# A change to a kernel

A Trainium2 kernel in raw Bass. Each change is traced through the code before it is run; then its result is given, and at the end why.

## The inputs

From the reference program:

~~~python
D_MODEL = 1024
BATCH = 1
SEQ = 256
DEPTH = 2
N_EVEN = (DEPTH + 1) // 2
N_ODD = DEPTH // 2
MLSTM_HEADS = 4
MLSTM_HEAD_DIM = 128
MLSTM_W = MLSTM_HEADS * MLSTM_HEAD_DIM
MLSTM_CHUNK = 128
CONV_K = 4
NSA_HEADS = 8
NSA_GROUPS = 2
NSA_HPG = NSA_HEADS // NSA_GROUPS
NSA_HEAD_DIM = 64
NSA_W = NSA_HEADS * NSA_HEAD_DIM
NSA_KV_W = NSA_GROUPS * NSA_HEAD_DIM
CMP_LEN = 32
CMP_STRIDE = 16
CMP_HIDDEN = 128
SEL_BLOCK = 64
SEL_TOPK = 16
WINDOW = 512
Q_BLOCK = 128
ROPE_THETA = 500000.0
ROPE_DIM = NSA_HEAD_DIM // 4
EVEN_MIX_W = MLSTM_W + NSA_W
MLSTM_SPLITS = (MLSTM_W,) * 5 + (MLSTM_HEADS, MLSTM_HEADS)
NSA_SPLITS = (NSA_W,) + (NSA_KV_W,) * 6 + (3 * NSA_HEADS, NSA_W)
MLSTM_COLS = sum(MLSTM_SPLITS)
NSA_COLS = sum(NSA_SPLITS)
EVEN_IN_COLS = MLSTM_COLS + NSA_COLS
HGRN_HEADS = 8
HGRN_HEAD_DIM = 128
HGRN_W = HGRN_HEADS * HGRN_HEAD_DIM
HGRN_CHUNK = 64
ODD_IN_COLS = 4 * HGRN_W
EPS = 1e-6
NEG = -1e30
DEPTH_2 = 1
N_META = 16
BLOCK = 128
HEAD_DIM = 64
D_FF = 2816
def setup_inputs(seed=0):
    out = dict(first_inputs(seed))
    for name, value in second_inputs(seed + 1).items():
        if name != "x":
            out[name + "_2"] = value
    return out
def setup_inputs(seed=0):
    import zlib
    import numpy as np
    out = dict(_drawn_inputs(seed))
    spreads = {}
    factors = {'mlstm_conv_b': 8.0,
     'mlstm_head_norm': 8.0,
     'nsa_q_norm': 8.0,
     'nsa_k_norm': 8.0,
     'cmp_k_pos': 8.0,
     'cmp_v_pos': 3.322,
     'hgrn_head_norm': 4.989,
     'ffn1_norm_2': 7.26,
     'mix_norm_2': 4.452,
     'rwkv_w_up_2': 4.806,
     'rwkv_k_k_2': 200.0,
     'rwkv_k_a_2': 3.846,
     'rwkv_lnx_w_2': 195.586,
     'rwkv_lnx_b_2': 194.794,
     'ffn2_norm_2': 27.916,
     'final_norm_2': 22.902}
    for name, (base, spread) in spreads.items():
        noise = np.random.default_rng([zlib.crc32(name.encode()), seed]).standard_normal(out[name].shape)
        drawn = base * np.exp(spread * noise) if base else spread * noise
        out[name] = __import__('jax').numpy.asarray(drawn.astype(out[name].dtype))
    for name, factor in factors.items():
        out[name] = (out[name] * factor).astype(out[name].dtype)
    return out
~~~

## The kernel

This version passes the check below. Parts that the changes do not touch are left out, as marked.

~~~python
from contextlib import ExitStack
import numpy as np
import concourse.bass as bass
from concourse import mybir
F32 = mybir.dt.float32
F32R = mybir.dt.float32r
BF16 = mybir.dt.bfloat16
U32 = mybir.dt.uint32
ALU = mybir.AluOpType
ACT = mybir.ActivationFunctionType
AX = mybir.AxisListType
P = 128
D = 1024
KT = D // P
# ... lines 15 to 23 left out
SLOTS = 4
# ... lines 25 to 39 left out
U_EO = U_E + E_UNITS + C_UNITS
U_H = U_EO + KT
U_HO = U_H + H_UNITS
# ... lines 43 to 49 left out
H_F, H_Q, H_Z0, H_IV, H_Z1 = 0, 8, 16, 17, 25
# ... lines 51 to 151 left out
def pack(i):
# ... lines 153 to 251 left out
    x_in = np.concatenate([meta_t, x_t], 2)
    return {"stream": stream, "vec": vec, "row": row, "mat": mat, "cst": constants(),
            "x": np.ascontiguousarray(x_in, np.float32)}
# ... lines 255 to 274 left out
def used_by(g):
    if G_E <= g < G_E + E_UNITS:
        return even_unit(g - G_E) + 1
    for g0, u0, n in ((G_EO, U_EO, KT), (G_H, U_H, H_UNITS), (G_HO, U_HO, KT),
# ... lines 279 to 284 left out
def program(nc, stream, vec_d, row_d, mat_d, cst_d, x_d, out_d):
    with ExitStack() as ctx:
# ... lines 287 to 289 left out
        def S(name):
            for engine, names in ONCE.items():
                if name in names:
                    name = engine + "_once"
            if name not in sems:
                sems[name] = ctx.enter_context(nc.semaphore(name))
            return sems[name]
# ... lines 297 to 300 left out
        ring = sb("ring", [P, SLOTS, KT * P])
        whi = sb("whi", [P, SLOTS, KT * P], F32R)
        wlo = sb("wlo", [P, SLOTS, KT * P], F32R)
        aH = sb("aH", [P, KT, TT], F32R)
        aL = sb("aL", [P, KT, TT], F32R)
        xT = sb("xT", [P, KT, TT])
# ... lines 307 to 362 left out
        early = ExitStack()
        fF = sb("fF", [P, 8, T], at=early)
        early.close()
        hA = sb("hA", [P, 8, 2, P], at=hg)
        fK = sb("fK", [P, 8, T], at=hg)
        fQ = sb("fQ", [P, 8, T], at=hg)
        fZ = mixT[:, :, TM:TT]
        fC = flat_sq
        ivt = sb("ivt", [P, 2, D], at=hg)
        dif = sb("dif", [P, 2, 8 * T], at=hg)
        qkl = sb("qkl", [P, 2, 8 * T], at=hg)
        lbs = sb("lbs", [P, 6, 8], at=hg)
        hX = sb("hX", [P, 8, P], at=hg)
        hg.close()
        b1.close()
        ff = ExitStack()
        fact = sb("fact", [P, 2, TT], at=ff)
        fH = sb("fH", [P, FT, TT], F32R, at=ff)
        fL = sb("fL", [P, FT, TT], F32R, at=ff)
        fth = sb("fth", [P, 4, TT], at=ff)
        fhalf = sb("fhalf", [P, TT], at=ff)
        ff.close()
        mx = ExitStack()
        pr = sb("pr", [P, 14, 1 + TT], at=mx)
        pA = sb("pA", [P, 4, TT], at=mx)
        pK = sb("pK", [P, 4, TT], at=mx)
        pT = sb("pT", [P, 4, TT], at=mx)
        yT = sb("yT", [P, 4, TT], at=mx)
        eL = sb("eL", [P, 4, 5], at=mx)
        state = sb("state", [P, 2, 4, 64], at=mx)
        AR = hT[:].rearrange("p (m w) t -> p m w t", w=2)
        BK = sq[:].rearrange("p (m w) t -> p m w t", w=2)
        att = ExitStack()
        pC = sb("pC", [P, 4, TT], at=att)
        pD = sb("pD", [P, 4, TT], at=att)
        sbq = sb("sbq", [P, 4, TT], at=att)
        sbk = sb("sbk", [P, 4, 3 * P], at=att)
        sbv = sb("sbv", [P, 4, 3 * P], at=att)
        sbvt = sb("sbvt", [P, 3, 512], at=att)
        zl = sb("zl", [P, 2, 432], at=att)
        zp = sb("zp", [P, 2, 432], at=att)
        zA = sb("zA", [P, 2, 432], at=att)
        pS = sb("pS", [P, 4, 1 + TT], at=att)
        att.close()
        rw = ExitStack()
        rA = sb("rA", [P, 17, 192], at=rw)
        rN0 = sb("rN0", [P, 17, 64], at=rw)
        rGI = sb("rGI", [P, 2, 17, 64], at=rw)
        rN = sb("rN", [P, 2, 17, 64], at=rw)
        rX = sb("rX", [P, 17, 64], at=rw)
        rWA = sb("rWA", [P, 17, P], at=rw)
        rUM = rWA
        tokv = sb("tokv", [P, 17, 64], at=rw)
        tokb = rN[:].rearrange("p w q t -> p (w q t)")[:, 0:2048].rearrange("p (w g) -> p w g", w=2)
        phi = sb("phi", [P, 3, 4, 64], at=rw)
        rR = rN0[:].rearrange("p q t -> p (q t)").rearrange("p (j t) -> p j t", j=4)
        rw.close()
        tail = pT[:].rearrange("p a b -> p (a b)")
        tailA = tail[:, 0:128].rearrange("p (w t) -> p w t", w=2)
        tailB = tail[:, 128:256].rearrange("p (w t) -> p w t", w=2)
        tailV = tail[:, 256:320]
        mx.close()
        def V(name, i=0):
            return vec[:, VEC[name] + i:VEC[name] + i + 1]
        def C(name, n=P, rows=P):
            at = CST[name]
            return cst[0:rows, at:at + n] if at < CST1 else cst1[0:rows, at - CST1:at - CST1 + n]
        def mid(ap, n):
            return ap.unsqueeze(1).broadcast_to([ap.shape[0], n, ap.shape[-1]])
        def end(ap, n):
            return ap.unsqueeze(2).broadcast_to([ap.shape[0], ap.shape[1], n])
        def in_order(eng, own):
            n = {}
            def step(ins, sem=own):
                key = next((e for e, names in ONCE.items() if sem in names), sem)
                n[key] = n.get(key, 0) + 1
                assert key == sem or once(sem)[1] == n[key], sem
                ins.then_inc(S(sem), 1)
                eng.wait_ge(S(sem), n[key])
            return step, n
# ... lines 443 to 449 stand in the diff
                sp.dma_start(ring[:, s, :], stream[s]).then_inc(S(f"w_ready{s}"), 16)
            sp.dma_start(row[:], row_d.broadcast_to([P, NROW])).then_inc(S("consts_in"), 16)
            sp.dma_start(cst[:, 2 * P:], cst_d[:, 2 * P:CST1]).then_inc(S("consts_in"), 16)
            sp.dma_start(cst1[:], cst_d[:, CST1:NCST]).then_inc(S("consts_in"), 16)
            sp.dma_start(mat[:], mat_d).then_inc(S("consts_in"), 16)
            rounds = N_UNITS // SLOTS
            with sp.Fori(1, rounds) as it:
                for s in range(SLOTS):
                    sp.wait_ge(S("w_split"), it * SLOTS + (s + 1 - SLOTS))
                    sp.dma_start(ring[:, s, :], stream[it * SLOTS + s]).then_inc(S(f"w_ready{s}"), 16)
            for u in range(rounds * SLOTS, N_UNITS):
                sp.wait_ge(S("w_split"), u - SLOTS + 1)
                sp.dma_start(ring[:, u % SLOTS, :], stream[u]).then_inc(S(f"w_ready{u % SLOTS}"), 16)
            sp.wait_ge(S("norm_h"), len(NORMS) * KT)
            sp.dma_start(out_d, hT[:, :, TM:TT]).then_inc(S("out_done"), 16)
            sp.wait_ge(S("out_done"), 16)
        @block.gpsimd
        def _(pool):
            def low(s, u):
                pool.wait_ge(S("w_high"), u + 1)
                nc.gpsimd.tensor_tensor(wlo[:, s, :], ring[:, s, :], whi[:, s, :].bitcast(F32),
                                        ALU.subtract).then_inc(S("w_split"), 1)
            def lows(u0, u1):
                r0, r1 = -(-u0 // SLOTS), u1 // SLOTS
                for u in range(u0, r0 * SLOTS):
                    low(u % SLOTS, u)
                if r1 > r0:
                    with pool.Fori(r0, r1) as it:
                        for s in range(SLOTS):
                            low(s, it * SLOTS + s)
                for u in range(r1 * SLOTS, u1):
                    low(u % SLOTS, u)
            def decays(lev):
                b = (LEVELS + (P,))[lev - 1]
                n = 8 * T // (2 * b)
                cv = fC.rearrange("p (n w) -> p n w", w=2 * b)
                d = dif[:, (lev - 1) % 2, :].rearrange("p (n w) -> p n w", w=2 * b)
                if lev >= 3:
                    pool.wait_ge(S("lev_qk"), 2 * lev - 2)
                if lev < 8:
                    nc.gpsimd.tensor_tensor(d, cv, cv[:, :, b - 1:b].broadcast_to([P, n, 2 * b]), ALU.subtract).then_inc(S("lev_d"), 1)
                else:
                    nc.gpsimd.tensor_tensor(d[:, :, 0:b], cv[:, :, 0:b], cv[:, :, b - 1:b].broadcast_to([P, n, b]),
                                            ALU.subtract).then_inc(S("lev_d"), 1)
                    nc.gpsimd.tensor_copy(d[:, :, b:], cv[:, :, b:]).then_inc(S("lev_d"), 1)
            def inverse_starts():
                one = C("istack", 64).unsqueeze(1).broadcast_to([P, 17, 64])
                pool.wait_ge(S("bk_ready"), 2)
                pool.wait_ge(S("sb_out"), 4)
                for i in range(2):
                    nc.gpsimd.tensor_copy(rGI[:, i], one).then_inc(S("r_fill"), 1)
                for li in range(5):
                    if li == 0:
                        pool.wait_ge(S("r_n0"), 2)
                        pool.wait_ge(S("r_n0t"), 1)
                    if li >= 2:
                        pool.wait_ge(S("r_x"), level_count(li - 2, len(groups_at(RW_LEVELS[li - 2])) - 1))
# ... lines 507 to 513 stand in the diff
            decays(2)
            lows(U_HO, U_HO + SLOTS)
            for lev in range(3, 9):
                decays(lev)
            lows(U_HO + SLOTS, U_PO + SLOTS)
            inverse_starts()
            lows(U_PO + SLOTS, N_UNITS)
        @block.tensor
        def _(pe):
            def mm(out, lhsT, rhs, start=True, stop=True):
                return nc.tensor.matmul(out, lhsT, rhs, start=start, stop=stop, skip_group_check=True)
            def mm3(out, l_high, l_low, r_high, r_low, start, stop):
                mm(out, l_high, r_high, start, False)
                mm(out, l_high, r_low, False, False)
                return mm(out, l_low, r_high, False, stop)
            def weights(u):
                pe.wait_ge(S("w_split"), u + 1)
                return [w[:, u % SLOTS, :].rearrange("p (k n) -> p k n", n=P) for w in (whi, wlo)]
            def bank(g):
                if g >= MM_BANKS:
                    who = OWNER[g - MM_BANKS]
                    pe.wait_ge(S("drained_" + who), drained(who, g - MM_BANKS))
                return g % MM_BANKS
            def feature_tile(u, g, t0, ready):
                (wh, wl), b = weights(u), bank(g)
                for k in range(KT):
                    pe.wait_ge(S(ready[0]), ready[1] + k + 1)
                    m = mm3(ps[:, b, 0:TT - t0], wh[:, k, :], wl[:, k, :], aH[:, k, t0:TT], aL[:, k, t0:TT],
                            k == 0, k == KT - 1)
                m.then_inc(S("w_used"), 1)
            def feature_pair(u, g, t0, ready):
                parts = [weights(u + j) + [bank(g + j)] for j in range(2)]
                for k in range(KT):
                    pe.wait_ge(S(ready[0]), ready[1] + k + 1)
                    for wh, wl, b in parts:
                        m = mm3(ps[:, b, 0:TT - t0], wh[:, k, :], wl[:, k, :], aH[:, k, t0:TT], aL[:, k, t0:TT],
                                k == 0, k == KT - 1)
                        if k == KT - 1:
                            m.then_inc(S("w_used"), 1)
            def token_pair(u, g, ready):
                pe.wait_ge(S("w_split"), u + 2)
                assert u % SLOTS + 1 < SLOTS
                b = bank(g + 1)
                wh, wl = [w[:, u % SLOTS:u % SLOTS + 2, :] for w in (whi, wlo)]
                for tt in range(2):
                    for k in range(KT):
                        pe.wait_ge(S(ready[0]), ready[1] + k + 1)
                        tok, at = slice(TM + tt * P, TM + tt * P + P), slice(k * P, (k + 1) * P)
                        m = mm3(ps[:, b, tt * T:(tt + 1) * T], aH[:, k, tok], aL[:, k, tok],
                                wh[:, :, at], wl[:, :, at], k == 0, k == KT - 1)
                m.then_inc(S("w_used"), 2)
            def filler(n):
                for _ in range(n):
                    mm(ps[:, 6, 0:432], C("ones"), cst[:, 0:432])
            def norm(tag, n):
                i = NORMS.index(tag)
                if i == 0:
                    pe.wait_ge(S("early_in"), 32)
                else:
                    filler(1)
                pe.wait_ge(S("norm_sum"), (KT - 2) * (i + 1))
                mm(ps[:, 7, 0:n], C("ones"), sq[:, 0, 0:n], True, False)
                pe.wait_ge(S("norm_sq"), KT * (i + 1))
                mm(ps[:, 7, 0:n], C("ones"), sq[:, KT - 1, 0:n], False, True).then_inc(S("norm_ss"), 1)
                if i and tag != "final":
                    filler(3)
            def even_in():
                ready = ("norm_h", 0)
                between = {13: queries_ss, 15: queries_rot, 17: doubled, C_AFTER - 1: compress, 23: transposed,
                           24: second_layer, 26: kc_ss, 28: kc_rot, 30: forget_sums, 32: gate_rows}
                feature_pair(U_E, G_E, TM, ready)
                for j in range(2, E_UNITS):
                    if j in (E_VSW, E_V, E_V + 2):
                        token_pair(even_unit(j), G_E + j, ready)
                    elif E_OWNER[j] == "a":
                        feature_tile(even_unit(j), G_E + j, TM, ready)
                    if j in between:
                        between[j]()
            def queries_ss():
                pe.wait_ge(S("consts_in"), 64)
# ... lines 594 to 755 left out
            def hgrn_in():
                ready = ("norm_h", KT)
                feature_pair(U_H, G_H, TM, ready)
                for j in range(2, H_UNITS):
                    if H_OWNER[j] == "a":
                        feature_tile(U_H + j, G_H + j, TM, ready)
                    elif (j - H_IV) % 2 == 0:
                        token_pair(U_H + j, G_H + j, ready)
# ... lines 764 to 804 left out
            def ffn(tag, u0, g0, first):
                d0 = drained("v", g0 - 1)
                def gate_up(it, f4):
                    for j in range(2 * f4, 2 * f4 + 2):
                        pe.wait_ge(S("w_split"), it * 8 + (u0 + j + 1))
                        pe.wait_ge(S("drained_v"), it * 8 + (d0 + j - 3))
                        s = (u0 + j) % SLOTS
                        for k in range(KT):
                            at = slice(k * P, (k + 1) * P)
                            m = mm3(ps[:, (g0 + j) % MM_BANKS, 0:TT], whi[:, s, at], wlo[:, s, at], aH[:, k, :], aL[:, k, :],
# ... lines 815 to 1059 left out
                    for j in whole:
                        for a in range(2):
                            m = mm(ps[halves[a], (0, 1, 5, 4, 0)[c], j * n:(j + 1) * n], state[halves[a], c % 2, j, :],
                                   rR[halves[a], j, start:start + n])
                    m.then_inc(S("r_ys"), 1)
                def advanced(c):
                    pe.wait_ge(S("r_state"), c)
                    pe.wait_ge(S("r_phic"), c)
                    for j in whole:
                        for a in range(2):
                            m = mm(ps[halves[a], chunk_bank(c), 256 + j * 64:256 + j * 64 + 64], phi[halves[a], c - 1, j, :],
                                   state[halves[a], c % 2, j, :], False, True)
                    m.then_inc(S("r_s"), 1)
                outputs(0)
                advanced(1)
                outputs(1)
                carried(1)
                advanced(2)
                tail_outputs()
                carried(2)
                advanced(3)
                carried(3)
                pe.wait_ge(S("r_state"), 4)
                carried(4)
                pe.wait_ge(S("y_done"), 1)
                for j in range(4):
                    m = mm(ps[:, j, 0:TT], C("blk"), yT[:, j, :])
                m.then_inc(S("gn_mean"), 1)
                pe.wait_ge(*once("bonus_in"))
                for j in range(4):
                    m = mm(ps[:, 4 + j, 0:TT], C("blk"), pK[:, j, :])
                m.then_inc(S("bonus"), 1)
                pe.wait_ge(*once("gn_sq"))
                for j in range(4):
                    m = mm(ps[:, j, 0:TT], C("blk"), pT[:, j, :])
                m.then_inc(S("gn_var"), 1)
                pe.wait_ge(*once("bonus_out"))
                for j in range(4):
                    m = mm(ps[:, 4 + j, 0:TT], mat[:, MAT["gup"] + j * P:MAT["gup"] + (j + 1) * P], pr[:, 13, 1:1 + TT])
                m.then_inc(S("g_out"), 1)
                pe.wait_ge(*once("gn_rs"))
            norm("norm0", T)
            even_in()
            mlstm()
            attention()
            project(U_EO, G_EO, 0, TM)
            norm("norm1", T)
            hgrn_in()
            hgrn()
            project(U_HO, G_HO, 1, TM)
            norm("ffn1", TT)
            ffn("ffn1", U_F1, G_F1, 0)
            norm("mix", TT)
            mixer_in()
            rwkv()
            project(U_PO, G_PO, 2, 0)
            norm("ffn2", TT)
            ffn("ffn2", U_F2, G_F2, FT)
            norm("final", TT)
        @block.scalar
        def _(act):
            step, act_n = in_order(act, "act_step")
            def func(out, in_, f, sem="act_step", **kw):
                step(nc.scalar.activation(out, in_, f, **kw), sem)
            LOG_EXP = "natural_log_exp_and_others"
            def square(tag, k, c0, n):
                if tag != "norm0":
                    act.wait_ge(S(before_norm[tag][0]), before_norm[tag][1] + k + 1)
                func(sq[:, k, 0:n], xT[:, k, c0:c0 + n], ACT.Square, "norm_sq")
            def norm(tag, n):
                act.wait_ge(S("norm_ss"), NORMS.index(tag) + 1)
                func(rstd[:, 0:n], ps[:, 7, 0:n], ACT.Ln, scale=1.0 / D, bias=eps[:, 0:1])
                func(rstd[:, 0:n], rstd[:, 0:n], ACT.Exp, "norm_rstd", scale=-0.5)
                if tag != "final":
                    for k in range(KT):
                        act.wait_ge(S("norm_x"), NORMS.index(tag) * KT + k + 1)
                        func(aH[:, k, TT - n:TT], hT[:, k, TT - n:TT], ACT.Copy, "norm_hi")
            def mix_high(ready, seen, tiles, c0):
                for i, k in enumerate(tiles):
                    act.wait_ge(S(ready), seen + i + 1)
# ... lines 1140 to 1147 stand in the diff
                act.wait_ge(S("setup"), 4)
                act.wait_ge(S("early_in"), 32)
                norm("norm0", T)
                for u in range(2, SLOTS):
                    high(u)
            def squares_behind(tag, u0, n_units, g0, c0, n):
                nc.scalar.preload_act_table_set(LOG_EXP)
                k = 0
                for u in range(u0, u0 + n_units):
                    ahead(u)
                    while k < KT and used_by(g0 + k) <= u:
                        square(tag, k, c0, n)
                        k += 1
                for k in range(k, KT):
                    square(tag, k, c0, n)
                norm(tag, n)
            def ahead(u, it=0):
                if u + SLOTS >= N_UNITS:
                    return
                v = u + SLOTS
                act.wait_ge(S("w_used"), it * 8 + (u + 1))
                high(v, it)
            def high(v, it=0):
                act.wait_ge(S(f"w_ready{v % SLOTS}"), it * (8 // SLOTS * 16) + 16 * (v // SLOTS + 1))
                nc.scalar.activation(whi[:, v % SLOTS, :], ring[:, v % SLOTS, :], ACT.Copy).then_inc(S("w_high"), 1)
            def ahead_of(u0, n):
                for u in range(u0, u0 + n):
                    ahead(u)
            before_norm = {"norm1": ("drained_v", drained("v", G_EO - 1)), "ffn1": ("drained_v", drained("v", G_HO - 1)),
                           "mix": ("drained_v", drained("v", G_F1 + GU_UNITS - 1)), "ffn2": ("drained_v", drained("v", G_PO - 1)),
                           "final": ("drained_v", drained("v", G_F2 + GU_UNITS - 1))}
            def drain(g, out, width=T, bias=None, rows=P):
                act.wait_ge(S("w_used"), used_by(g))
                kw = {"bias": bias} if bias is not None else {}
                func(out, ps[0:rows, g % MM_BANKS, 0:width], ACT.Identity, "drained_a", **kw)
            def even_in():
                dst = {E_KC: kcvc[:, 0, :], E_KC + 1: kcvc[:, 1, :], E_SMALL: smallT[:]}
                for j in range(6):
                    dst[E_NQK + j] = nqk[:, j, :]
                for j in range(8):
                    dst[E_QK + j] = qkpre[:, j, 3:3 + T]
                    dst[E_OZ + j] = oz[:, j, :]
                for j in range(4):
                    dst[E_NZ + j] = nz[:, j, :]
                between = {7: queries_sq, 13: queries_rs, C_AFTER - 1: hidden, 23: by_feature, 24: second_layer,
                           26: kc_rs, 28: forget_log, 31: silu}
                for j in range(E_UNITS):
                    if E_OWNER[j] == "a":
                        drain(G_E + j, dst[j], bias=V("ev_b", j))
                    ahead(even_unit(j))
                    if j in between:
                        between[j]()
            def queries_sq():
                func(rs[:], nqk[:], ACT.Square, "nqk_sq")
            def queries_rs():
                act.wait_ge(*once("nqk_ss"))
                for j, b in enumerate((4, 5, 7)):
                    func(rs[:, 2 * j:2 * j + 2, :], ps[:, b, :].rearrange("p (a b) -> p a b", a=2), ACT.Ln, scale=1.0 / 64, bias=eps[:, 0:1])
                func(rs[:], rs[:], ACT.Exp, "nqk_rs", scale=-0.5)
            def hidden():
                ahead_of(U_C, C_UNITS)
                act.wait_ge(*once("hx_x"))
                func(hx[:, 1, :], hx[:, 0, :], ACT.Square, "hx_sq")
                act.wait_ge(*once("hx_arg"))
                func(hx[:, 2, :], hx[:, 1, :], ACT.Tanh, "hx_th", scale=0.7978845608028654)
            def by_feature():
                act.wait_ge(*once("hx_t"))
                func(hf[:, :, 0:2 * NCMP], ps[:, 6, 320:384].rearrange("p (k n) -> p k n", k=2)[:, :, 0:2 * NCMP], ACT.Copy, "hx_f")
            def second_layer():
                act.wait_ge(*once("w2_done"))
                func(vct[:], ps[0:NCMP, 6, 128:256], ACT.Copy)
                func(kct[:, 0, :], ps[:, 6, 64:64 + NCMP], ACT.Copy)
                func(kct[:, 1, :], kct[:, 0, :], ACT.Square, "kc_sq")
            def kc_rs():
                act.wait_ge(*once("kc_ss"))
                func(kct[:, 3, :], ps[:, 6, 256:256 + NCMP], ACT.Ln, scale=1.0 / 64, bias=eps[:, 0:1])
                func(kct[:, 3, :], kct[:, 3, :], ACT.Exp, "kc_rs", scale=-0.5)
            def forget_log():
                act.wait_ge(S("fgate"), 2)
                func(gl[:, 1, :], gl[:, 0, :], ACT.Abs)
# ... lines 1228 to 1283 left out
            def hgrn_in():
                act.wait_ge(*once("lb_arg"))
                func(lbs[:, 0, :], lbs[:, 0, :], ACT.Tanh, "lb_th", scale=0.5)
                for j in range(H_UNITS):
# ... lines 1288 to 1290 left out
                    ahead(U_H + j)
# ... lines 1292 to 1404 left out
                        act.wait_ge(S("sb_av"), m + 1)
                        func(mixT[:, m, :], ps[:, 7, 0:TT], ACT.Copy, "sb_out")
                    if j in between:
                        between[j]()
            def rwkv():
                pair = lambda p: slice(8 * p, 8 * p + 8)
                by_head = lambda b: ps[:, b, :].rearrange("p (h j) -> p h j", j=64)
                for p in range(2):
                    act.wait_ge(S("r_ab"), 2)
                    func(rN0[:, pair(p), :], ps[:, 6:8, p * 256:(p + 1) * 256].rearrange("p a (j t) -> p a j t", j=4), ACT.Copy, "r_n0")
                for i, (out, b) in enumerate(((rWA[:, pair(0), 64:128], 3), (tokv[:, pair(0), :], 5),
                                              (rWA[:, pair(1), 64:128], 4), (tokv[:, pair(1), :], 6))):
                    act.wait_ge(S("r_tok"), i + 1)
                    func(out, by_head(b), ACT.Copy, "r_tokc")
                act.wait_ge(S("r_tok"), 5)
                func(rWA[:, 16, 64:128], ps[:, 7, 0:64], ACT.Copy)
                func(tokv[:, 16, :], ps[:, 7, 64:128], ACT.Copy, "r_tokc")
                for g, b in ((0, 3), (1, 4)):
                    act.wait_ge(S("r_w"), g + 1)
                    func(rWA[:, pair(g), 0:64], by_head(b), ACT.Copy, "r_wc")
                act.wait_ge(S("r_w"), 3)
                func(rWA[:, 16, 0:64], ps[:, 5, 0:64], ACT.Copy, "r_wc")
                for li, b in enumerate(RW_LEVELS):
                    for g in groups_at(b):
                        q0, n = RW_GROUPS[g]
                        act.wait_ge(S("r_x"), level_count(li, g))
                        func(rX[:, q0:q0 + n, :], ps[:, (0, 1, 7)[g], 0:64 * n].rearrange("p (q t) -> p q t", q=n), ACT.Copy, "r_xc")
                for g, b in ((0, 0), (1, 4)):
                    act.wait_ge(S("r_u"), g + 1)
                    func(rUM[:, pair(g), :].rearrange("p (b h) t -> p b h t", b=2),
                         ps[:, b:b + 2, :].rearrange("p b (h t) -> p b h t", h=4), ACT.Copy, "r_uc")
                act.wait_ge(S("r_u"), 3)
                func(rUM[:, 16, :], ps[:, 7, 0:P], ACT.Copy, "r_uc")
                for p in range(2):
                    act.wait_ge(S("r_r"), p + 1)
                    for e in range(2):
                        at = 128 * p + 64 * e
                        func(yT[:, :, at:at + 64], ps[:, 4 * p + e, 256:512].rearrange("p (j t) -> p j t", j=4), ACT.Copy,
                             "r_y0c" if e else "act_step")
                act.wait_ge(S("r_r"), 3)
                func(yT[:, :, 256:TT], ps[:, 0, 64:128].rearrange("p (j t) -> p j t", j=4), ACT.Copy, "r_y0c")
                act.wait_ge(S("gn_d"), 4)
                func(pT[:], yT[:], ACT.Square, "gn_sq")
                act.wait_ge(*once("gn_var"))
                nc.scalar.preload_act_table_set(LOG_EXP)
                func(pT[:], ps[:, 0:4, 0:TT], ACT.Ln, scale=1.0 / 64, bias=eps[:, 1:2])
                func(pT[:], pT[:], ACT.Exp, "gn_rs", scale=-0.5)
                mix_high("mix_x", 4 + KT, range(4, KT), 0)
            norm0()
            even_in()
            mlstm()
            attention()
            squares_behind("norm1", U_EO, KT, G_EO, TM, T)
            hgrn_in()
            hgrn()
            squares_behind("ffn1", U_HO, KT, G_HO, 0, TT)
            ffn(U_F1, G_F1, 0)
            squares_behind("mix", U_F1 + GU_UNITS, DN_UNITS, G_F1 + GU_UNITS, 0, TT)
            mixer_in()
            rwkv()
            squares_behind("ffn2", U_PO, KT, G_PO, 0, TT)
            ffn(U_F2, G_F2, FT)
            squares_behind("final", U_F2 + GU_UNITS, DN_UNITS, G_F2 + GU_UNITS, 0, TT)
        @block.vector
        def _(dve):
            step, dve_n = in_order(dve, "dve_step")
            def tt(out, a, b, op, sem="dve_step"):
                step(nc.vector.tensor_tensor(out, a, b, op), sem)
            def ts(out, a, s1, s2, op0, op1=None, sem="dve_step"):
                if op1 is None:
                    step(nc.vector.tensor_scalar(out, a, s1, s2, op0), sem)
                else:
                    step(nc.vector.tensor_scalar(out, a, s1, s2, op0, op1), sem)
            def stt(out, a, s, b, op0, op1, sem="dve_step"):
                step(nc.vector.scalar_tensor_tensor(out=out, in0=a, scalar=s, in1=b, op0=op0, op1=op1), sem)
            def add_square(tag, k, n):
                dve.wait_ge(S("norm_sq"), NORMS.index(tag) * KT + k + 1)
                tt(sq[:, 0, 0:n], sq[:, 0, 0:n], sq[:, k, 0:n], ALU.add, "norm_sum")
            def norm(tag, c0, n, w):
                i = NORMS.index(tag) * KT
# ... lines 1485 to 1490 stand in the diff
                split = tag != "final"
                for j in range(KT + 2):
                    if j < KT:
                        nc.vector.scalar_tensor_tensor(out=hT[:, j, c0:c0 + n], in0=xT[:, j, c0:c0 + n], scalar=V(w, j),
                                                       in1=rstd[:, 0:n], op0=ALU.mult, op1=ALU.mult)\
                            .then_inc(S("norm_x" if split else "norm_h"), 1)
                    if split and j >= 2:
                        k = j - 2
                        dve.wait_ge(S("norm_hi"), i + k + 1)
                        nc.vector.tensor_tensor(aL[:, k, c0:c0 + n], hT[:, k, c0:c0 + n], aH[:, k, c0:c0 + n].bitcast(F32),
                                                ALU.subtract).then_inc(S("norm_h"), 1)
                dve.wait_ge(S("norm_h"), i + KT)
            def mix_low(n, k, c0):
                dve.wait_ge(S("mix_hi"), n)
                tt(aL[:, k, c0:TT], mixT[:, k, c0:TT], aH[:, k, c0:TT].bitcast(F32), ALU.subtract, "mix_split")
            def mix_split(k, c0):
                step(nc.vector.tensor_copy(aH[:, k, c0:TT], mixT[:, k, c0:TT]))
                tt(aL[:, k, c0:TT], mixT[:, k, c0:TT], aH[:, k, c0:TT].bitcast(F32), ALU.subtract, "mix_split")
            def setup():
                for j, v in enumerate((EPS, LNX_EPS, 1.0, 10 * float(np.log(2.0)))):
                    step(nc.vector.memset(eps[:, j:j + 1], v), "setup")
                step(nc.vector.memset(qkpre[:, :, 0:3], 0.0), "setup")
            def masks():
                dve.wait_ge(S("consts_in"), 64)
                step(nc.vector.tensor_copy(ident_bf[:], C("ident")), "setup")
                ts(before_bf[:], C("gt"), BIG, None, ALU.mult, sem="setup")
                ts(notyet_bf[:], C("nge"), BIG, None, ALU.mult, sem="setup")
                ts(later_bf[:], C("nge"), 1.0, -BIG, ALU.add, ALU.mult, sem="setup")
                ts(vec[:, VEC["nmu"]:VEC["nmu"] + 14], vec[:, VEC["mu"]:VEC["mu"] + 14], -1.0, 1.0, ALU.mult, ALU.add, sem="setup")
                ts(vec[:, VEC["w0"]:VEC["w0"] + 8], vec[:, VEC["w0"]:VEC["w0"] + 8], 0.5, None, ALU.mult, sem="setup")
                ts(vec[:, VEC["mnorm"]:VEC["mnorm"] + 4], vec[:, VEC["mnorm"]:VEC["mnorm"] + 4], 0.25, None, ALU.mult, sem="setup")
                ts(vec[:, VEC["hnorm"]:VEC["hnorm"] + 8], vec[:, VEC["hnorm"]:VEC["hnorm"] + 8], 0.5, None, ALU.mult, sem="setup")
                ts(vec[:, VEC["nqk"]:VEC["nqk"] + 4], vec[:, VEC["nqk"]:VEC["nqk"] + 4], 0.125, None, ALU.mult, sem="setup")
            def drain_pair(g, outs, off):
                dve.wait_ge(S("w_used"), used_by(g + 1))
                for j, out in enumerate(outs):
                    src = ps[:, (g + 1) % MM_BANKS, :].rearrange("p (t u n) -> p t u n", t=2, u=2)[:, :, j, :]
                    tt(out, src, mid(row[:, off + j * P:off + (j + 1) * P], 2), ALU.add, "drained_v")
            def convolved(j):
                dve.wait_ge(S("drained_a"), drained("a", G_E + E_QK + j))
                c = lambda tap: V("conv_w", 4 * j + tap)
                ts(qk[:, j, :], qkpre[:, j, 0:T], c(0), V("conv_b", j), ALU.mult, ALU.add)
                for tap in range(1, 4):
                    stt(qk[:, j, :], qkpre[:, j, tap:tap + T], c(tap), qk[:, j, :], ALU.mult, ALU.add,
                        "conv" if tap == 3 else "dve_step")
            def even_in():
                drain_pair(G_E + E_VSW, [vsw[:, 0], vsw[:, 1]], ROW["vs"])
                for j in range(3):
                    convolved(j)
                dve.wait_ge(*once("nqk_rs"))
                for j in range(6):
                    stt(nqk[:, j, :], nqk[:, j, :], V("nqk", j), rs[:, j, :], ALU.mult, ALU.mult, "nqk_n")
                for j in range(3, 5):
                    convolved(j)
                dve.wait_ge(*once("nqk_rot"))
                for j, b in enumerate((4, 5, 7)):
                    tt(rs[:, 2 * j:2 * j + 2, :], ps[:, b, :].rearrange("p (a b) -> p a b", a=2), mid(C("sin", T), 2), ALU.mult, "rope_done")
                tt(nqk[:], nqk[:], mid(C("cos", T), 6), ALU.mult)
                tt(nqk[:], nqk[:], rs[:], ALU.add, "rope_done")
                for j in range(5, 8):
                    convolved(j)
                compress()
                for j in (0, 2):
                    drain_pair(G_E + E_V + j, [vtok[:, :, (j + i) * P:(j + i + 1) * P] for i in range(2)], ROW["v"] + j * P)
                hidden()
                dve.wait_ge(*once("small_t"))
                step(nc.vector.tensor_copy(small[:], ps[:, 5, 0:64].rearrange("p (t n) -> p t n", t=2)))
                for j in range(2):
                    tt(gl[:, 0, 4 * j:4 * j + 4], small[:, j, 4:8], row[:, ROW["fbias"]:ROW["fbias"] + 4], ALU.add, "fgate")
                dve.wait_ge(*once("kc_rs"))
                stt(kct[:, 2, :], kct[:, 0, :], V("kcn"), kct[:, 3, :], ALU.mult, ALU.mult, "kc_n")
                dve.wait_ge(*once("log1p"))
                stt(gl[:, 3, :], gl[:, 0, :], 0.0, gl[:, 2, :], ALU.min, ALU.subtract, "logf")
                dve.wait_ge(*once("kc_rot"))
                tt(kct[:, 0, :], ps[:, 6, 288:288 + NCMP], C("sinc", NCMP), ALU.mult)
                tt(kct[:, 3, :], kct[:, 2, :], C("cosc", NCMP), ALU.mult)
                tt(kct[:, 3, :], kct[:, 3, :], kct[:, 0, :], ALU.add, "kc_ready")
            def compress():
                dve.wait_ge(*once("dup_done"))
                for kind in range(2):
# ... lines 1571 to 1580 left out
                tt(xcL[:], xc[:], xcH[:].bitcast(F32), ALU.subtract, "xc_ready")
# ... lines 1582 to 1590 left out
            def mlstm():
                dve.wait_ge(*once("bcum"))
                step(nc.vector.tensor_copy(gl[:, 4, :], ps[:, 4, 0:8]), "gate_cols")
                tt(gl[:, 5, :].rearrange("p (a b) -> p a b", a=2), small[:, :, 0:4], gl[:, 4, :].rearrange("p (a b) -> p a b", a=2),
                   ALU.subtract, "gate_cols")
# ... lines 1596 to 1629 left out
            def attention():
# ... lines 1631 to 1636 left out
                tt(pc[:], pc[:], end(cs[:, 0, :], NCMP), ALU.subtract, "cmp_sub")
# ... lines 1638 to 1678 left out
            def residual(tag, g0, c0, scale=1.0):
                for m in range(KT):
# ... lines 1681 to 1683 left out
                    stt(xT[:, m, c0:TT], ps[:, (g0 + m) % MM_BANKS, 0:TT - c0], scale, xT[:, m, c0:TT], ALU.mult, ALU.add, "drained_v")
            def hgrn_in():
                lb = lambda j: lbs[:, j, :]
                l0, l1 = vec[:, VEC["lb0"]:VEC["lb0"] + 8], vec[:, VEC["lb1"]:VEC["lb1"] + 8]
                tt(lb(0), l0, l1, ALU.subtract, "lb_arg")
# ... lines 1689 to 1709 left out
                for j in range(0, 8, 2):
                    drain_pair(G_H + H_IV + j, [ivt[:, :, (j + i) * P:(j + i + 1) * P] for i in range(2)], ROW["iv"] + j * P)
# ... lines 1712 to 1753 left out
            def ffn(u0, g0, first):
                d0 = drained("v", g0 - 1)
                def pair(it, f4, f):
# ... lines 1757 to 1769 left out
                    nc.vector.tensor_tensor(fL[:, f, :], prod, fH[:, f, :].bitcast(F32),
                                            ALU.subtract).then_inc(S("ffn_split"), 1)
# ... lines 1772 to 1780 left out
            def mixer_in():
# ... lines 1782 to 1795 left out
                def keys():
                    dve.wait_ge(*once("kk_rs"))
                    tt(pK[:], pK[:], pT[:], ALU.mult)
                    for j in range(4):
                        ts(pT[:, j, :], pA[:, j, :], 1.0, V("k_a", j), ALU.subtract, ALU.mult)
# ... lines 1801 to 1807 left out
                def exclusive():
                    tt(pD[:], pC[:], pD[:], ALU.subtract, "cum_x")
# ... lines 1810 to 1960 left out
~~~

## The check

Each version is built for the chip and then run in the instruction-level simulator with its race detector on. The run must end, and the outputs must be finite and agree with the reference within bounds. A version can fail by a data race, a semaphore race, a deadlock, NaN or inf, wrong values, a read of memory that it has not written, or a refusal by the build. The simulator fills memory that was never written with NaN and refuses most reads of bytes that still belong to an earlier tile.

## Change 1, to the kernel above

~~~diff
--- before.py
+++ after.py
@@ -443,7 +443,8 @@
         block = ctx.enter_context(nc.Block())
         @block.sync
         def _(sp):
-            sp.dma_start(xT[:], x_d).then_inc(S("x_in"), 16)
+            for k in range(0, KT, 2):
+                sp.dma_start(xT[:, k:k + 2, :], x_d[:, k:k + 2, :]).then_inc(S("x_in"), 16)
             sp.dma_start(vec[:], vec_d).then_inc(S("early_in"), 16)
             sp.dma_start(cst[:, 0:2 * P], cst_d[:, 0:2 * P]).then_inc(S("early_in"), 16)
             for s in range(SLOTS):
@@ -507,7 +508,8 @@
                     m = C("rlev", 6 * 64)[:, (li + 1) * 64:(li + 2) * 64]
                     nc.gpsimd.tensor_tensor(rN[:, li % 2], rN0[:], m.unsqueeze(1).broadcast_to([P, 17, 64]),
                                             ALU.mult).then_inc(S("r_n"), 1)
-            lows(0, U_H + H_IV + 6)
+            pool.wait_ge(S("w_split"), 2)
+            lows(2, U_H + H_IV + 6)
             pool.wait_ge(*once("q_ready"))
             decays(1)
             lows(U_H + H_IV + 6, U_HO)
@@ -1140,8 +1142,8 @@
                     func(aH[:, k, c0:TT], mixT[:, k, c0:TT], ACT.Copy, "mix_hi")
             def norm0():
                 nc.scalar.preload_act_table_set(LOG_EXP)
-                act.wait_ge(S("x_in"), 16)
                 for k in range(KT):
+                    act.wait_ge(S("x_in"), 16 * (k // 2 + 1))
                     square("norm0", k, TM, T)
                 for u in range(2):
                     high(u)
@@ -1485,6 +1487,9 @@
                 if tag == "norm0":
                     for k in range(1, KT - 1):
                         add_square(tag, k, n)
+                    for u in range(2):
+                        dve.wait_ge(S("w_high"), u + 1)
+                        tt(wlo[:, u, :], ring[:, u, :], whi[:, u, :].bitcast(F32), ALU.subtract, "w_split")
                 dve.wait_ge(S("norm_rstd"), NORMS.index(tag) + 1)
                 if tag == "norm0":
                     dve.wait_ge(S("early_in"), 32)
~~~

### Trace

1. The hunks, in order.
 - Sync queue: one DMA of `xT[:]` on `x_in` becomes four, `xT[:, k:k + 2, :]` for k = 0, 2, 4, 6. Each adds 16 to `x_in`, 64 in all.
 - GpSimd: `lows(0, ...)` becomes a wait for `w_split` 2 and `lows(2, ...)`.
 - ScalarE `norm0`: the single `x_in` 16 wait becomes `16 * (k // 2 + 1)` before each square.
 - VectorE `norm`, tag "norm0": two subtractions write `wlo[:, 0:2]` and increment `w_split`, after the six `add_square` calls.

2. Shapes. `xT` is [P, 8, TT]. The slices 0:2, 2:4, 4:6 and 6:8 cover it once, with no overlap. Both DMA sides take the same slice, and partitions stay in dim 0. Nothing is left unloaded.

3. VectorE operands. `tt(wlo[:, u, :], ring[:, u, :], whi[:, u, :].bitcast(F32), ALU.subtract, "w_split")` has the form and memories of the GpSimd `low`: SBUF only, all operands starting at partition 0. `ring` slots 0 and 1 come from the sync DMAs on `w_ready0` and `w_ready1`. `high(u)` waits for those before writing `whi` and raising `w_high`, and VectorE waits for `w_high` at u + 1. So both sources are written first.

4. Can two engines incrementing `w_split` confuse a wait? `step` uses key "w_split": VectorE increments and waits for 1, then increments and waits for 2. GpSimd runs `pool.wait_ge(S("w_split"), 2)` before its first increment, so values 1 and 2 come only from VectorE and 3 onward only from GpSimd. Consumers waiting for u + 1 see units in order. This closes on that GpSimd wait.

5. `lows(2, ...)` by hand: r0 = -(-2 // 4) = 1, so `range(2, 4)` does units 2 and 3 (slots 2, 3, `w_high` 3, 4). The loop then starts at it = 1 with unit 4, slot 0. No unit is done twice. The sync refill of slot 0 at it = 1 waits for `w_split` 1, after VectorE's read of `ring` slot 0; slot 1 waits for 2, likewise.

6. Does VectorE block in a cycle? Its `add_square` calls for k = 1..6 need `norm_sq` 2..7 from ScalarE. They give `norm_sum` 6, which TensorE wants as (KT - 2) * 1 = 6. VectorE then waits for `w_high` 1 and 2. ScalarE issues `high(0)` and `high(1)` right after its eight squares, before its waits for `setup`, `early_in` and `norm_ss`. Those highs need only the sync DMAs, and the first four ring DMAs have no `w_split` wait in the lines shown. No cycle forms. The start of `norm` and VectorE's closing call order are left out, but nothing printed turns this around.

7. Now `x_in`. The four DMAs are issued back to back from the sync queue, `for k in range(0, KT, 2): sp.dma_start(...).then_inc(S("x_in"), 16)`, with no wait between them, so all four can be in flight. ScalarE waits for 16 at k = 0, 1; 32 at k = 2, 3; 48 at k = 4, 5; 64 at k = 6, 7. Does 16 mean that the first slice has landed? The Trainium skill page on DMA says that each participating SDMA engine posts its own +1 as its share lands, that completion is not FIFO per issuing engine, and that when two DMAs in flight share one semaphore a partial threshold can be filled by the later DMA's early completions. With 128 partitions k is 16 engines. Say engine 15 still owes its share of slice 0:2 while engine 0 has finished slices 0:2 and 2:4: the count is 15 + 1 = 16. ScalarE passes and squares `xT[:, 0, ...]` with engine 15's partitions not landed.

8. Does another wait cover that read? In `square`, tag "norm0" skips the `before_norm` wait, so `x_in` is the only order between the DMA and `xT` reads at k = 0..5. The thresholds 32 and 48 have the same fault. Only 64 counts every increment.

9. Compare the other shared counters. `early_in` takes two DMAs and is waited for at 32, its whole total. `consts_in` takes four and is waited for at 64. The ring uses one semaphore per slot, `w_ready{s}`, with a refill only after that slot was consumed. None of these rests on a partial sum of DMAs in flight, whereas `x_in` now does. Being on one queue does not repair it, by the same page.

10. Later reads of `xT`, by VectorE in `norm`, come behind `norm_rstd`, which follows all eight squares and the full count 64. Those are ordered.

11. Weighing. The `w_split` handover, slot reuse and operand legality hold. The fault is the partial `x_in` wait at 16, which increments of different DMAs can meet. It stands at the very start of the kernel and in the program's structure on every schedule. The stale read of `xT` is its consequence, so the forecast is a report of a semaphore race at the `x_in` waits.

Verdict before the run: it fails with a semaphore race (chance of passing: 8 in 100).

### Result

The version failed with a semaphore race.

~~~text
SemaphoreRace: Activation (I-8322) waits for semaphore $100 x_in >= 16, which can be met by SP (I-52) (incremented it to 16) and also by SP (I-55) (incremented it to 64): on hardware the wait may pass after either.
~~~

## Trying a fix

Step 7 found it: the message's `x_in >= 16` is ScalarE's first wait, and I-52 (to 16) and I-55 (to 64) are SP slice DMAs in flight together. A repair needs one semaphore per slice, each waited for at its whole total, which keeps the four loads concurrent.

~~~diff
--- before.py
+++ after.py
@@ -445,5 +445,5 @@
         def _(sp):
             for k in range(0, KT, 2):
-                sp.dma_start(xT[:, k:k + 2, :], x_d[:, k:k + 2, :]).then_inc(S("x_in"), 16)
+                sp.dma_start(xT[:, k:k + 2, :], x_d[:, k:k + 2, :]).then_inc(S(f"x_in{k // 2}"), 16)
             sp.dma_start(vec[:], vec_d).then_inc(S("early_in"), 16)
             sp.dma_start(cst[:, 0:2 * P], cst_d[:, 0:2 * P]).then_inc(S("early_in"), 16)
@@ -1144,5 +1144,5 @@
                 nc.scalar.preload_act_table_set(LOG_EXP)
                 for k in range(KT):
-                    act.wait_ge(S("x_in"), 16 * (k // 2 + 1))
+                    act.wait_ge(S(f"x_in{k // 2}"), 16)
                     square("norm0", k, TM, T)
                 for u in range(2):
~~~

Each `x_in0` to `x_in3` receives one DMA's 16 and is waited for at 16, so no other DMA can fill the count. All four waits precede the later reads of `xT`. The patch adds three semaphores net, and the total is not printed; a left-out wait on `x_in` would also hang, though none is likely. The `w_split` handover looks ordered, so a pass is expected. Chance of passing: 85 in 100.

The patched version passed the check.

The run confirms that the patched version builds with its three added semaphores and that no left-out wait on `x_in` hangs, which the forecast could only call unlikely. The patch cures the fault: each slice of `xT` is waited for at its own full 16. It gives up neither the four loads in flight nor the `w_split` handover, at the price of those semaphores. One semaphore per slice was not the only possible repair: a single wait for 64 before the first square would count every increment too, but no square could then start before all four slices had landed. The patched version was not run on a chip.

## Why change 1 failed

The deciding rule is on the Trainium skill's DMA page: DMAs in flight that share a semaphore can fill a partial threshold with each other's increments, so a wait for one of them alone needs a semaphore that only that DMA is incrementing; a wait for the whole total does not. Before the change a single DMA fed `x_in`, and its wait at 16 was the whole total.

A chip would be exposed too: the page reports stale data read on trn2 in one test program with this pattern. How often it would strike here was not run.

The trace in hindsight. Steps 7 and 8 decided it, and both hold: the example of 15 + 1 increments adds up, and `if tag != "norm0"` does skip the `before_norm` wait.

One remark in step 6 is false: the start of VectorE's `norm` is not left out, since its first two lines stand in the listing and the next ones in the diff. Its conclusion that no cycle forms does not suffer by it. VectorE's closing call order, which the step also names, does stand in left-out lines.

The patched version keeps the `w_split` handover of steps 4 to 6, and the simulator's check reported no fault in it. Step 9's contrast with `early_in` at 32 and `consts_in` at 64 agrees with the printed increments: two and four DMAs of 16.

To carry over. When DMAs that can be in flight together share one semaphore, as after one DMA is split into several, check whether any wait stops short of the sum of all their increments; such a wait does not show which of them has landed.
